# A change to a kernel

A Trainium2 kernel in raw Bass. Each change is traced through the code before it is run; then its result is given, and at the end why.

## The inputs

From the reference program:

~~~python
D_MODEL = 1024
BATCH = 1
SEQ = 512
DEPTH = 1
DEC_BATCH = 1
DEC_SEQ = 32
PAST_LEN = 128
CHUNK = 64
WINDOW = 128
WIN_CHUNKS = WINDOW // CHUNK
BAND = (WIN_CHUNKS + 1) * CHUNK
D_MIX = D_MODEL
HEAD_DIM = 64
N_HEADS = 8
N_KV_HEADS = 2
GQA_GROUP = N_HEADS // N_KV_HEADS
D_ATTN = N_HEADS * HEAD_DIM
D_KV = N_KV_HEADS * HEAD_DIM
D_CONV = D_MIX - D_ATTN
CONV_WIDTH = 3
D_FF = 2816
D_PLE = 256
RMS_EPS = 1e-6
ATTN_SCALE = HEAD_DIM ** -0.5
Q_END = D_ATTN
K_END = Q_END + D_KV
V_END = K_END + D_KV
B_END = V_END + D_CONV
C_END = B_END + D_CONV
D_IN = C_END + D_CONV
kernel_name = 'hymba_swa_sink_shortconv_macaron_ple_step'
_drawn_inputs = setup_inputs
def setup_inputs(seed: int = 0) -> dict:
    key = jax.random.key(seed)
    ks = iter(jax.random.split(key, 40))
    nrm = lambda shape, scale=1.0: jax.random.normal(next(ks), shape, jnp.float32) * scale
    gain = lambda dim: 1.0 + nrm((DEPTH, dim), 0.01)
    return {
        'x_prompt': nrm((BATCH, SEQ, D_MODEL)),
        'x_sample': nrm((DEC_BATCH, DEC_SEQ, D_MODEL)),
        'cache_attn_k': nrm((DEPTH, DEC_BATCH, WINDOW, N_KV_HEADS, HEAD_DIM)),
        'cache_attn_v': nrm((DEPTH, DEC_BATCH, WINDOW, N_KV_HEADS, HEAD_DIM)),
        'cache_conv': nrm((DEPTH, DEC_BATCH, CONV_WIDTH - 1, D_CONV)),
        'p_prompt': nrm((DEPTH, BATCH, SEQ, D_PLE)),
        'p_sample': nrm((DEPTH, DEC_BATCH, DEC_SEQ, D_PLE)),
        'norm_ffn1_pre': gain(D_MODEL),
        'w_ffn1_gate_up': nrm((DEPTH, D_MODEL, 2 * D_FF), D_MODEL ** -0.5),
        'w_ffn1_down': nrm((DEPTH, D_FF, D_MODEL), D_FF ** -0.5),
        'norm_ffn1_post': gain(D_MODEL),
        'norm_mix_pre': gain(D_MODEL),
        'w_in': nrm((DEPTH, D_MODEL, D_IN), D_MODEL ** -0.5),
        'conv_w': nrm((DEPTH, CONV_WIDTH, D_CONV), CONV_WIDTH ** -0.5),
        'attn_sinks': nrm((DEPTH, N_HEADS), 0.5),
        'norm_attn_out': gain(D_ATTN),
        'norm_conv_out': gain(D_CONV),
        'w_out': nrm((DEPTH, D_MIX, D_MODEL), D_MIX ** -0.5),
        'norm_mix_post': gain(D_MODEL),
        'norm_ffn2_pre': gain(D_MODEL),
        'w_ffn2_gate_up': nrm((DEPTH, D_MODEL, 2 * D_FF), D_MODEL ** -0.5),
        'w_ffn2_down': nrm((DEPTH, D_FF, D_MODEL), D_FF ** -0.5),
        'norm_ffn2_post': gain(D_MODEL),
        'norm_ple_pre': gain(D_MODEL),
        'w_ple_gate': nrm((DEPTH, D_MODEL, D_MODEL), D_MODEL ** -0.5),
        'w_ple_proj': nrm((DEPTH, D_PLE, D_MODEL), D_PLE ** -0.5),
        'norm_ple_post': gain(D_MODEL),
    }
def setup_inputs(seed=0):
    import zlib
    import numpy as np
    out = dict(_drawn_inputs(seed))
    spreads = {}
    factors = {'norm_ffn1_pre': 5.996,
     'norm_ffn1_post': 8.0,
     'norm_mix_pre': 3.765,
     'attn_sinks': 64.0,
     'norm_attn_out': 198.06,
     'norm_conv_out': 198.196,
     'norm_mix_post': 46.658,
     'norm_ffn2_pre': 197.291,
     'norm_ffn2_post': 200.0,
     'norm_ple_pre': 171.639,
     'norm_ple_post': 200.0,
     'cache_conv': 4.669}
    for name, (base, spread) in spreads.items():
        noise = np.random.default_rng([zlib.crc32(name.encode()), seed]).standard_normal(out[name].shape)
        drawn = base * np.exp(spread * noise) if base else spread * noise
        out[name] = __import__('jax').numpy.asarray(drawn.astype(out[name].dtype))
    for name, factor in factors.items():
        out[name] = (out[name] * factor).astype(out[name].dtype)
    return out
~~~

## The kernel

This version passes the check below. Parts that the changes do not touch are left out, as marked.

~~~python
from contextlib import ExitStack
import concourse.bass as bass
from concourse import mybir
F32 = mybir.dt.float32
F32R = mybir.dt.float32r
ALU = mybir.AluOpType
ACT = mybir.ActivationFunctionType
AX_X = mybir.AxisListType.X
P = 128
SLOTS = 4
MAXK = 11
A, B = 0, 1
def encoder_layer(nc, t):
    SEQ, D = t["x_prompt"].shape[1:]
    DEC = t["x_sample"].shape[1]
    T = SEQ + DEC
    HT = T // 2
    KD = D // P
    FF = t["w_ffn1_down"].shape[1]
    KF = FF // P
    WINDOW = t["cache_attn_k"].shape[2]
    KP = t["p_prompt"].shape[3] // P
    DA = t["norm_attn_out"].shape[1]
    KA = DA // P
    CHUNK, DH = 64, 64
# ... lines 26 to 28 left out
    TB = SEQ - HT
    XT = SEQ // P + 1
    VE = DA + 2 * P
    assert KF == 2 * MAXK and KD + KP <= MAXK and WINDOW == P and D == 2 * DA and KD == 8 and KA == 4
    MIX = ["k", "v", "q0", "q1", "q2", "q3", "c0", "x0", "c1", "x1", "b0", "b1",
# ... lines 34 to 41 left out
    for name, n, un, kt in STAGES:
        C0[name], U0[name] = chunks, units
        chunks, units = chunks + n, units + un
# ... lines 45 to 49 left out
    DOWN_GROUPS = KD // 2
    LEAD = 3
    slot_of = [(c + (2 if c >= C0["mix"] + MIX.index("b2") else 0)) % SLOTS for c in range(NCHUNK)]
    before = [max([b for b in range(c) if slot_of[b] == slot_of[c]], default=None) for c in range(NCHUNK)]
# ... lines 54 to 61 left out
    PAIRS = [(i, h) for g in range(0, NCL, 2) for h in (0, 1) for i in range(g, min(g + 2, NCL))]
# ... lines 63 to 67 left out
    BLOCK = {1: (0, 0), 2: (0, 1), 7: (1, 2), 5: (1, 3), 6: (2, 4), 3: (2, 5), 4: (3, 6)}
# ... lines 69 to 81 left out
    FFN = {"up1": 0, "down1": 0, "up2": 1, "down2": 1}
# ... lines 83 to 86 left out
    SUM0 = {"start": 0, "down1": 2, "mix": 6, "out": 10, "down2": 14, "ple": 18}
# ... lines 88 to 90 left out
    TASKS = [(c, p) for p in range(2) for c in range(NCH)] + [("sample", 0)]
    NTASK = len(TASKS)
    MIX_ATTN0 = 10
    ctx = ExitStack()
    with ctx:
# ... lines 96 to 106 left out
        rpre = sb("rpre", [P, 2, HT])
# ... lines 108 to 118 left out
        X_LO = WEIGHTS + 2 * SLOTS * MAXK * P * 4
# ... lines 120 to 127 left out
        y_down = at(X_LO, ("y_down", [P, KD, T], F32))
# ... lines 129 to 145 left out
        zq, cv, cinp, ac, zk, rs, den = at(
# ... lines 147 to 149 left out
        (m_hi, zv, v_band, probs, probs_t, k_cache, v_cache, k_new, k_own, v_own, conv_rows, conv_new, rmix, ssm,
         sinks, sink, nsink, mx, nm, se, es) = at(
# ... lines 152 to 156 left out
             ("rmix", [P, 2, HT], F32), ("ssm", [P, 4, HT], F32),
             ("sinks", [P, 8], F32), ("sink", [P, 3, 2], F32), ("nsink", [P, 3, 2], F32),
             ("mx", [P, 2, 2], F32), ("nm", [P, 2, 2], F32), ("se", [P, 2, 2], F32), ("es", [P, 2, 2], F32))
        y_out = at(UPPER + 20 * TILE, ("y_out", [P, KD, T], F32))
        pT_hi, pT_lo, y_ple, p_tok, out_tok, y_gain, rms_tok, rstd_tok = at(
            LOWER, ("pT_hi", [P, 2 * KP, T], F32R), ("pT_lo", [P, 2 * KP, T], F32R), ("y_ple", [P, KD, T], F32),
            ("p_tok", [P, XT, T], F32), ("out_tok", [P, XT, D], F32), ("y_gain", [P, KD, T], F32),
# ... lines 164 to 170 stand in the diff
            if stage_of[c][:2] != "up":
                return w_split[:, slot_of[c], part, 0:width_of[c], :]
            return w_up3[:, part] if slot_of[c] == 3 else w_up[:, slot_of[c], part]
        def x_high(ci, k, h):
            t, k = (x_hi_up, k) if ci in (0, 2) else (x_hi_a, k) if k < KD - 2 else (x_hi_b, k - (KD - 2))
            return t[:, k, h * HT:(h + 1) * HT]
        def x_low(ci, k, h):
            return (x_lo_up if ci in (0, 2) else x_lo)[:, k, h * HT:(h + 1) * HT]
# ... lines 179 to 202 left out
        x_in = [sem(f"x_in{i}") for i in range(XT)]
# ... lines 204 to 207 left out
        first_squared, squared, summed, sum_done = sem("first_squared"), sem("squared"), sem("summed"), sem("sum_done")
        rooted, inverted = sem("rooted"), sem("inverted")
# ... lines 210 to 227 left out
        scored, max_made, neg_max, sink_arg = sem("scored"), sem("max_made"), sem("neg_max"), sem("sink_arg")
        exp_made, den_made, den_inv, probs_ready = sem("exp_made"), sem("den_made"), sem("den_inv"), sem("probs_ready")
        turned_p, probs_turned, pv_done, attn_ready = sem("turned_p"), sem("probs_turned"), sem("pv_done"), sem("attn_ready")
        m_scaled, m_hi_made, m_ready = sem("m_scaled"), sem("m_hi_made"), sem("m_ready")
        p_turned, p_hi_made, p_ready = sem("p_turned"), sem("p_hi_made"), sem("p_ready")
# ... lines 233 to 235 left out
        MIX_UNITS = [(m, h) for g in range(0, len(MIX), 4) for h in (A, B)
# ... lines 237 to 242 left out
        def task_keys(d):
            c = TASKS[d][0]
            return WINDOW + DEC if c == "sample" else min(c + 1, 3) * CHUNK
# ... lines 246 to 294 left out
        def psum(n):
            return bank[:, n % 4, 0:HT]
        def half(tile, k, h):
            return tile[:, k, h * HT:(h + 1) * HT]
# ... lines 299 to 308 stand in the diff
            return (misc[:, 0:2], misc[:, 2:4], misc[:, 0:2], misc[:, 2:4], bank[:, 0:2])[tt]
        TOKEN_SUMS = [((0, 1), misc[:, 3]), ((2, 3, 4), bank[:, 3])]
        def sum_place(n):
            return 2 * (n % 2) if SUM0["mix"] <= n < SUM0["out"] else SUM_HALF[n]
        def sum_bank(n):
            return misc[:, sum_place(n), 0:HT]
        block = ctx.enter_context(nc.Block())
        @block.sync
        def _(sp):
# ... lines 318 to 341 left out
            def load_short(cs):
                for c in cs:
                    wait_raw(c)
                    for dst, src in chunk_loads(c):
                        sp.dma_start(dst, src).then_inc(w_loaded[slot_of[c]], 16)
            def load_gains():
                rows = "a (k p) -> (a k) p"
                for name in ("norm_ffn1_post", "norm_mix_pre", "norm_mix_post", "norm_ffn2_pre", "norm_ffn2_post",
                             "norm_ple_pre", "norm_ple_post"):
                    sp.dma_start(g_rows[COL[name]:COL[name] + KD, :], t[name].rearrange(rows, p=P)).then_inc(g_in, 16)
                for name, n, src in (("norm_conv_out", KA, t["norm_conv_out"].rearrange(rows, p=P)),
                                     ("conv_w", 3 * KA, t["conv_w"].rearrange("a j (k p) -> (a j k) p", p=P)),
                                     ("cache_conv", 2 * KA, t["cache_conv"].rearrange("a b j (k p) -> (a b j k) p", p=P))):
                    sp.dma_start(g_rows[COL[name]:COL[name] + n, :], src).then_inc(g_in, 16)
# ... lines 356 to 365 left out
            sp.dma_start(x_tok[0:DEC, XT - 1, :], t["x_sample"][0]).then_inc(x_in[XT - 1], 16)
            for s, d in (("up1", "down1"), ("up2", "down2")):
# ... lines 368 to 374 left out
                if s == "up1":
                    mix, flat, rows = C0["mix"], "a b w g d -> (a b w) (g d)", "a b j (k p) -> (a b j k) p"
                    load_short(range(mix, mix + SLOTS))
                    sp.wait_ge(unit_done, U0["mix"])
                    for name, dst in (("k", k_cache), ("v", v_cache)):
                        sp.dma_start(dst[:], t[f"cache_attn_{name}"][0, 0].rearrange("w g d -> w (g d)")).then_inc(cache_in, 16)
# ... lines 381 to 396 left out
            sp.dma_start(p_tok[0:DEC, XT - 1, 0:KP * P], t["p_sample"][0, 0]).then_inc(p_in, 16)
            load_short(range(C0["ple"] + SLOTS, NCHUNK))
            for tt in range(XT):
                dst = t["y_prompt"][0, tt * P:(tt + 1) * P, :] if tt < XT - 1 else t["y_sample"][0]
                for part in range(2):
                    cols = slice(part * D // 2, (part + 1) * D // 2)
                    sp.wait_ge(out_made, 2 * tt + part + 1)
                    sp.dma_start(dst[:, cols], out_tok[0:token_tile(tt), tt, cols]).then_inc(stored, 16)
            sp.wait_ge(stored, 16 * 2 * XT)
            sp.wait_ge(state_moved, 16 * 2)
        @block.gpsimd
        def _(pool):
# ... lines 409 to 414 left out
            def add(s, dst, first, i=0, per=0):
# ... lines 416 to 419 left out
                if first:
                    nc.gpsimd.tensor_copy(dst, sq[:, s % 2, :]).then_inc(summed, 1)
                else:
                    pool.wait_ge(summed, i * per + s)
                    nc.gpsimd.tensor_tensor(dst, dst, sq[:, s % 2, :], ALU.add).then_inc(summed, 1)
# ... lines 425 to 453 left out
            last_group(groups(SQ0["down1"], 2, DOWN_GROUPS), 2)
            pool.wait_ge(unit_done, U0["mix"])
# ... lines 456 to 466 left out
            last_group(groups(SQ0["down2"], 2, DOWN_GROUPS), 2)
# ... lines 468 to 471 left out
        def _(act):
# ... lines 473 to 485 left out
            def root(n, size):
                act.wait_ge(sum_done, n + 1)
                nc.scalar.activation(sum_bank(n), sum_bank(n), ACT.Sqrt, bias=eps[:], scale=1.0 / size)\
                    .then_inc(rooted, 1)
            def high(ci, k, h):
# ... lines 491 to 582 left out
            def evacuate(u, y_tile, s, i=0):
                act.wait_ge(unit_done, i * 4 + (u + 1))
                square(psum(u), s, i, 4).then_inc(squared, 1)
                nc.scalar.activation(y_tile, psum(u), ACT.Copy).then_inc(y_ready, 1)
# ... lines 587 to 595 left out
            def p_hi(n):
                act.wait_ge(p_turned, n + 1)
                for dst, src in p_parts(pT_hi, n):
                    i = nc.scalar.activation(dst, src, ACT.Copy)
                i.then_inc(p_hi_made, 1)
            def last_group(c, step, ci, s_a, n0, with_p=False):
                step(A, 0), step(A, 1)
                root(n0, D)
# ... lines 604 to 614 stand in the diff
                root(n0 + 2, D)
            def up_stage(n, s, d, ci, s_b, n_pre):
                c0 = C0[s]
                chain(ci, B, s_b, {} if ci else {2: lambda: root(0, D)})
                up_gate(s, 0)
                up_gate(s, 1)
                root(n_pre, D)
# ... lines 622 to 644 left out
            def down_stage(s, ci):
                g0, s0, n0, last, n = C0[s], SQ0[s], SUM0[s], DOWN_GROUPS - 1, FFN[s]
                for g in range(H_EARLY, len(H_GROUPS)):
                    hidden_hi(n, A, g)
                split_hi(g0 + 2), split_hi(g0 + 3)
                for g in range(len(H_GROUPS)):
                    hidden_hi(n, B, g)
                def step(i):
                    return lambda h, j: evacuate(U0[s] + 2 * h + j, half(y_down, i * 2 + j, h), s0 + 2 * h + j, i)
                group(g0, step(0))
                with act.Fori(1, last) as i:
                    group(g0, step(i), i)
                sl = s0 + 4 * last
                def last_step(h, j):
                    evacuate(U0[s] + 4 * last + 2 * h + j, half(y_down, 2 * last + j, h), sl + h * (2 + KD) + j)
                last_group(g0 + 4 * last, last_step, ci, sl + 2, n0, s == "down2")
# ... lines 661 to 664 left out
            for k in range(KD):
                if k % 2:
                    act.wait_ge(x_turned, k + 1)
                    nc.scalar.activation(r[:, k, 0:SEQ], misc[:, k % 4, :], ACT.Copy).then_inc(r_loaded_act, 1)
# ... lines 669 to 676 left out
            up_stage(0, "up1", "down1", 0, KD, 1)
            down_stage("down1", 1)
            def mix_first():
                chain(1, B, SQ0["mix"] - KD)
                root(SUM0["down1"] + 3, D)
            def softmax_exp(d):
# ... lines 683 to 689 stand in the diff
            def copy_probs(d):
                act.wait_ge(turned_p, d + 1)
                segs = segments(d)
                for n, (_, rows, place, _) in enumerate(segs):
                    a = nc.scalar.activation(
                        probs_t[0:rows, d % 2, 2 * place:2 * place + 2, :],
                        bT[0:rows, 2 * place * P:(2 * place + 2) * P].rearrange("p (g q) -> p g q", g=2), ACT.Copy)
                a.then_inc(probs_turned, 1)
            def mix_squares(first, last):
                for j in range(first, last):
                    n, k = MIX_SQUARES[j]
                    h, kind = divmod(n, 2)
                    if kind:
                        act.wait_ge(z_ready, MIX_UNITS.index((f"b{k}", h)) + 1)
                    else:
                        act.wait_ge(attn_ready, TASKS_A if h == A else NTASK)
                    square(half(ac, kind * KA + k, h), SQ0["mix"] + j).then_inc(squared, 1)
# ... lines 707 to 720 left out
            nc.scalar.activation(v_band[:, 0:4, :], bS.rearrange("p (m c) -> p m c", m=4), ACT.Copy).then_inc(band_ready, 1)
            act.wait_ge(turned_v, 2)
            nc.scalar.activation(v_band[:, 4:7, :], bT[:, 0:3 * P].rearrange("p (m c) -> p m c", m=3), ACT.Copy)
            nc.scalar.activation(v_band[0:CHUNK, 7, :], bT[0:CHUNK, 3 * P:4 * P], ACT.Copy).then_inc(band_ready, 1)
# ... lines 725 to 728 left out
            nc.scalar.activation(k_own[:], bS[0:DEC, 3 * P:4 * P], ACT.Copy).then_inc(band_ready, 1)
# ... lines 730 to 757 left out
            nc.scalar.activation(conv_new[:], bT[0:4 * KA, 0:P], ACT.Copy).then_inc(conv_out, 1)
# ... lines 759 to 802 left out
            def token_roots(k):
                act.wait_ge(sum_done, SUM0["ple"] + k + 1)
                tiles, columns = TOKEN_SUMS[k]
                whole = [tt for tt in tiles if tt < XT - 1]
                i = nc.scalar.activation(rms_tok[:, whole[0]:whole[-1] + 1], columns[:, 0:len(whole)], ACT.Sqrt,
                                         bias=eps[:], scale=1.0 / D)
                if XT - 1 in tiles:
                    i = nc.scalar.activation(rms_tok[0:DEC, XT - 1:XT], columns[0:DEC, len(whole):len(whole) + 1],
                                             ACT.Sqrt, bias=eps[0:DEC], scale=1.0 / D)
                i.then_inc(tok_rooted, 1)
            ple_gate(0)
            chain(3, B, SQ0["ple"] - KD)
# ... lines 815 to 822 stand in the diff
                    token_roots(0)
                if g == 2 * DOWN_GROUPS - 1:
                    nc.scalar.activation(rms_tok[:, XT:XT + 1], eps[:], ACT.Sqrt)
# ... lines 826 to 834 left out
        def _(dve):
# ... lines 836 to 839 left out
            def invert(n, dst):
                dve.wait_ge(rooted, n + 1)
                nc.vector.reciprocal(dst, sum_bank(n)).then_inc(inverted, 1)
                dve.wait_ge(inverted, n + 1)
            def chain_r(ci, h, y, n, after={}):
                post, e0 = CHAIN[ci][0], 16 * (ci - 1) + 8 * h
                def scale(k):
                    nc.vector.tensor_tensor(half(y, k, h), sum_bank(n), half(y, k, h), ALU.mult).then_inc(y_scaled, 1)
                invert(n, sum_bank(n))
                scale(0)
                for k in range(KD):
                    if k + 1 < KD:
                        scale(k + 1)
                    dve.wait_ge(y_scaled, e0 + k + 1)
                    nc.vector.scalar_tensor_tensor(half(r, k, h), half(y, k, h), gain(post, k), half(r, k, h),
                                                   ALU.mult, ALU.add).then_inc(r_ready, 1)
                    if k in after:
                        after[k]()
            def chain_lo(ci, h, ks=range(KD)):
                for k in ks:
                    dve.wait_ge(x_hi_made, 16 * ci + 8 * h + k + 1)
                    nc.vector.scalar_tensor_tensor(x_low(ci, k, h), half(r, k, h), gain(CHAIN[ci][1], k),
                                                   x_high(ci, k, h).bitcast(F32), ALU.mult, ALU.subtract)\
                        .then_inc(x_ready, 1)
# ... lines 864 to 884 left out
            def token_block(n, i):
                dst, a, b, op = ((4, t_raw[:, 0], x12[:], ALU.subtract), (3, x12[:], t_raw[:, 5], ALU.subtract),
# ... lines 887 to 890 left out
                nc.vector.tensor_tensor(t_raw[:, dst], a, b, op).then_inc(t_made[n], 1)
# ... lines 892 to 1026 left out
            def p_lo(n):
                dve.wait_ge(p_hi_made, n + 1)
                for (dst, src), (hi, _) in zip(p_parts(pT_lo, n), p_parts(pT_hi, n)):
                    i = nc.vector.tensor_tensor(dst, src, hi.bitcast(F32), ALU.subtract)
                i.then_inc(p_ready, 1)
            def last_group(c, ci, y, n0, with_p=False):
                def splits():
# ... lines 1034 to 1045 stand in the diff
                if ci == 2:
                    chain_lo(ci, A)
                elif not with_p:
                    chain_lo(ci, A, range(KD // 2, KD))
            def down_stage(s, ci):
                g0, last, n = C0[s], DOWN_GROUPS - 1, FFN[s]
                for g in range(H_EARLY, len(H_GROUPS)):
                    hidden_lo(n, A, g)
                split_lo(g0 + 2), split_lo(g0 + 3)
                for g in range(len(H_GROUPS)):
                    hidden_lo(n, B, g)
                second_half(g0)
                with dve.Fori(1, last) as i:
                    second_half(g0, None, i)
                last_group(g0 + 4 * last, ci, y_down, SUM0[s], s == "down2")
            def rest_of_gains():
                rest = slice(KD, nrows)
                dve.wait_ge(turned_g, 2)
                nc.vector.tensor_copy(gT[:, rest], misc[:, 2, rest]).then_inc(g_made, 1)
# ... lines 1065 to 1077 left out
            for k in range(0, KD, 2):
                dve.wait_ge(x_turned, k + 1)
                nc.vector.tensor_copy(r[:, k, 0:SEQ], misc[:, k % 4, :]).then_inc(r_loaded, 1)
# ... lines 1081 to 1097 left out
            def evacuate(v):
                (tile, h), u = MIX_UNITS[v], U0["mix"] + v
# ... lines 1100 to 1102 left out
                if kind == "v":
                    nc.vector.tensor_tensor(zv[:, h * HT:(h + 1) * HT], ps, scale, ALU.mult).then_inc(z_ready, 1)
                    return
                if kind == "q":
# ... lines 1107 to 1115 left out
                    for a, b, dst in pieces:
                        src, by = ps[:, a:b], scale[:, a:b]
                        if len(dst.shape) == 3:
                            src, by = (z.rearrange("p (c n) -> p c n", n=CHUNK) for z in (src, by))
# ... lines 1120 to 1123 left out
                if kind in "xb":
# ... lines 1125 to 1127 left out
                    dve.wait_ge(z_part, count["part"])
                if kind == "x":
                    dve.wait_ge(z_ready, MIX_UNITS.index((f"c{j}", h)) + 1)
                if kind == "b":
                    dve.wait_ge(conv_step, count[f"cv{j}{h}"])
                for n, (a, b) in enumerate(ranges):
# ... lines 1134 to 1141 left out
                    if kind == "x":
                        dst = cinp[:, j, token + pad:token + pad + b - a]
                        i = nc.vector.tensor_tensor(dst, dst, tmp[:, a:b], ALU.mult)
                    if kind == "b":
                        src = cv[:, j, token + pad - 2:token + pad - 2 + b - a]
                        i = nc.vector.tensor_tensor(ac[:, KA + j, token:token + b - a], src, tmp[:, a:b], ALU.mult)
                i.then_inc(z_ready, 1)
                if kind == "x":
# ... lines 1150 to 1153 left out
                    dst = cv[:, j, a:a + n]
                    for tap in range(3):
                        src, w = cinp[:, j, a + tap:a + tap + n], gain("conv_w", tap * KA + j)
                        if tap == 0:
                            i = nc.vector.tensor_scalar(dst, src, w, None, ALU.mult)
                        else:
                            dve.wait_ge(conv_step, count["conv"])
                            i = nc.vector.scalar_tensor_tensor(dst, src, w, dst, ALU.mult, ALU.add)
                        i.then_inc(conv_step, 1)
                        count["conv"] += 1
# ... lines 1164 to 1171 stand in the diff
                    .then_inc(neg_max, 1)
                dve.wait_ge(neg_max, d + 1)
                nc.vector.tensor_tensor(se[:, b, :], sink[:, p, :], nm[:, b, :], ALU.add).then_inc(sink_arg, 1)
            def softmax_scale(d):
                b, n = d % 2, task_keys(d)
                dve.wait_ge(exp_made, d + 1)
# ... lines 1178 to 1185 left out
            def attention_out(d):
                c, p = TASKS[d]
                dve.wait_ge(pv_done, d + 1)
                if c == "sample":
                    dst = ac[:, 0:KA, SEQ:T]
                else:
                    dst = ac[:, 2 * p:2 * p + 2, c * CHUNK:(c + 1) * CHUNK]
                nc.vector.tensor_copy(dst, bO[:, 0:P].rearrange("p (t n) -> p t n", n=dst.shape[2]))\
                    .then_inc(attn_ready, 1)
            def mix_scale(n):
                h, kind = divmod(n, 2)
                invert(SUM0["mix"] + n, rmix[:, kind, :])
                for k in range(KA):
                    src = half(ac, kind * KA + k, h)
                    nc.vector.tensor_tensor(src, src, rmix[:, kind, :], ALU.mult).then_inc(m_scaled, 1)
# ... lines 1201 to 1208 left out
            def sinks_by_row():
                dve.wait_ge(sink_in, 16)
                for e in range(2):
                    rows = slice(e * DH, (e + 1) * DH)
# ... lines 1213 to 1215 left out
                for q in range(4):
                    rows = slice(q * DEC, (q + 1) * DEC)
                    nc.vector.tensor_copy(sink[rows, 2, :], sinks[rows, q:8:4]).then_inc(sinks_made, 1)
                dve.wait_ge(sinks_made, 6)
                nc.vector.tensor_scalar(nsink[:], sink[:], -1.0, None, ALU.mult).then_inc(sinks_made, 1)
                dve.wait_ge(sinks_made, 7)
            c0 = C0["mix"]
# ... lines 1223 to 1235 stand in the diff
                if v < 8 and v >= 4:
                    split_lo(c0 + SLOTS + v % 4)
                if v > 8 and (v - 1) % 8 >= 4 and v <= 32:
                    split_lo(c0 + SLOTS + 4 * ((v - 1) // 8) + (v - 1) % 4)
                if v == 32:
                    for s, at in enumerate((SEQ, T + 2)):
# ... lines 1242 to 1271 left out
            def ple_mul(g):
                i, h = PLE_UNITS[g]
                for m in range(2):
                    u = U0["ple"] + 4 * g + 2 + m
                    dve.wait_ge(gate_act, PAIR0["ple"] + 2 * g + m + 1)
                    dve.wait_ge(unit_done, u + 1)
                    nc.vector.tensor_tensor(half(y_ple, 2 * i + m, h), psum(u), tG[:, m, :], ALU.mult).then_inc(h_made, 1)
# ... lines 1279 to 1288 left out
            def finish(tt):
# ... lines 1290 to 1292 left out
                for part in range(2):
                    out = out_tok[0:n, tt, part * D // 2:(part + 1) * D // 2]
                    nc.vector.scalar_tensor_tensor(out, out_banks(tt)[0:n, part, :], rstd_tok[0:n, tt:tt + 1], out,
# ... lines 1296 to 1303 stand in the diff
            invert(SUM0["down2"] + 3, rpre[:, B, :])
            for g in range(2, 2 * DOWN_GROUPS):
                ple_gate(g)
                ple_mul(g)
# ... lines 1308 to 1317 left out
        def _(pe):
            def product(u, tiles, hooks=None, marks=None):
                n = len(tiles)
                for k, (c, kk, hi, lo) in enumerate(tiles):
# ... lines 1322 to 1326 left out
                    mm = nc.tensor.matmul(psum(u), wl, hi, start=False, stop=(k == n - 1))
                    if marks and k in marks:
                        mm.then_inc(marks[k], 1)
                mm.then_inc(unit_done, 1)
            def all_sums(n, size=None):
                pe.wait_ge(summed, SUMMED[n])
# ... lines 1333 to 1341 stand in the diff
                for k in ks:
                    wait(k)
                    if k in hooks:
                        hooks[k]()
                    for u, c, ready in pair:
                        if k == 0:
                            ready()
                        for part in (0, 1):
                            nc.tensor.matmul(psum(u), chunk_part(c, part)[:, k, :], high(k, h),
                                             start=(k == 0 and part == 0), stop=False)
            def lo_pass(u, c, low, h, wait=None):
                for k in range(KD):
                    if wait:
                        wait(k)
# ... lines 1356 to 1369 stand in the diff
                    if n in hooks_lo:
                        hooks_lo[n]()
            def x_tiles(ci, c, h):
# ... lines 1373 to 1383 left out
            def seven(n, s):
                for j, p in SEVEN:
                    split, place = BLOCK[p]
# ... lines 1387 to 1408 left out
                    for k in range(4):
# ... lines 1410 to 1413 left out
                        mm = nc.tensor.matmul(out, lo[:, k, :], x_h, start=False, stop=(k == 3), skip_group_check=True)
                    mm.then_inc(product_done[n], 1)
            def up_stage(n, s, ci, hooks_hi, second, n_pre, after_b=lambda: None):
                for h in (A, B):
                    units = [(U0[s] + 2 * p + m, C0[s] + 2 * PAIRS[p][0] + m, lambda p=p, m=m: up_ready(s, p, m))
                             for p in (2 * h, 2 * h + 1) for m in range(2)]
                    if h == A:
# ... lines 1421 to 1427 stand in the diff
                    for m in range(2):
                        up_ready(s, p, m)
                        product(U0[s] + 2 * p + m, x_tiles(ci, C0[s] + 2 * PAIRS[p][0] + m, PAIRS[p][1]))
# ... lines 1431 to 1452 left out
            def down_stage(s, n, hooks_b):
                last = DOWN_GROUPS - 1
                down_group(s, 0, n)
                with pe.Fori(1, last) as i:
                    down_group(s, i, n)
                down_group(s, last, n, hooks_b)
            def turn(dst, src, n=P):
                return nc.tensor.transpose(dst, src, ident[0:n, 0:n])
            pe.wait_ge(consts, 4)
            pe.wait_ge(g_first_in, 16)
            turn(bank[:, 0, 0:KD], g_rows[0:KD, :], KD).then_inc(turned_g, 1)
            for k in range(KD):
                if k >= 4:
                    pe.wait_ge(r_loaded_act if k % 2 else r_loaded, (k - 4) // 2 + 1)
                for i in range(XT - 1):
                    if k == 0:
                        pe.wait_ge(x_in[i], 16)
                    tr = turn(misc[:, k % 4, i * P:(i + 1) * P], x_tok[:, i, k * P:(k + 1) * P])
                tr.then_inc(x_turned, 1)
            pe.wait_ge(x_in[XT - 1], 16)
            for k in range(KD):
                tr = turn(bank[:, 3, k * DEC:(k + 1) * DEC], x_tok[0:DEC, XT - 1, k * P:(k + 1) * P], DEC)
            tr.then_inc(x_turned, 1)
            def turn_gains():
                pe.wait_ge(g_in, 16 * 12)
                turn(misc[:, 2, 0:nrows], g_rows[:], nrows).then_inc(turned_g, 1)
# ... lines 1479 to 1497 stand in the diff
                if d:
                    pe.wait_ge(probs_turned, d)
                for first, rows, place, _ in segments(d):
                    for g in range(2):
                        at = (2 * place + g) * P
                        tr = turn(bT[0:rows, at:at + P], probs[:, d % 2, g, first:first + rows])
                tr.then_inc(turned_p, 1)
            def weigh(d):
                pe.wait_ge(probs_turned, d + 1)
# ... lines 1507 to 1514 stand in the diff
                mm.then_inc(pv_done, 1)
            def turn_kv(part):
                if part == 0:
                    pe.wait_ge(z_ready, 8)
                    for m in range(4):
                        tr = turn(bS[:, m * P:(m + 1) * P], zv[:, m * CHUNK:m * CHUNK + P])
                    tr.then_inc(turned_v, 1)
                    for m in range(4, 7):
                        tr = turn(bT[:, (m - 4) * P:(m - 3) * P], zv[:, m * CHUNK:m * CHUNK + P])
                    turn(bT[0:CHUNK, 3 * P:4 * P], zv[:, 7 * CHUNK:SEQ]).then_inc(turned_v, 1)
                else:
# ... lines 1526 to 1530 left out
                    turn(bS[0:DEC, 3 * P:4 * P], zk[:, SEQ + WINDOW:SEQ + WINDOW + DEC]).then_inc(turned_v, 1)
            def mix_ready(v):
                tile, h = MIX_UNITS[v]
                if h == A:
                    pe.wait_ge(lo_made, split_no[C0["mix"] + MIX.index(tile)])
                if v < 4:
                    pe.wait_ge(y_ready, Y0["down1"] + 2 * KD - 3 + v)
                else:
                    pe.wait_ge(z_ready, v - 3)
# ... lines 1540 to 1548 stand in the diff
                if v in (8, 9):
                    turn_kv(v - 8)
                d = v - MIX_ATTN0
# ... lines 1552 to 1564 stand in the diff
                    pe.wait_ge(rows_made, 1)
                    pe.wait_ge(probs_turned, NTASK)
                    turn(bT[0:4 * KA, 0:P], conv_rows[:].rearrange("p s r k -> p (s r k)")).then_inc(conv_turned, 1)
            def out_ready(v):
                if v % 8 < 4:
                    pe.wait_ge(lo_made, split_no[C0["out"] + v // 8 * 4 + v % 4])
                if v < 4:
                    pe.wait_ge(z_ready, len(MIX_UNITS) - 3 + v)
# ... lines 1573 to 1577 left out
            for v in range(2 * KD):
                i, h, pos = v // 8, v % 8 // 4, v % 4
                if i == 0 and pos == 0:
                    units = [(U0["out"] + w, C0["out"] + w % 4, lambda w=w: out_ready(w)) for w in range(v, v + 4)]
                    hooks = {6: lambda: all_sums(SUM0["mix"] + 3)} if h == A else {}
                    hi_pass(units[0:2], m_high, h, lambda k: pe.wait_ge(m_hi_made, 8 * h + k + 1), hooks)
                    hi_pass(units[2:4], m_high, h, lambda k: None)
                    for n, (u, c, _) in enumerate(units):
                        lo_pass(u, c, lambda k, h: half(m_lo, k, h), h, None if n else lambda k: pe.wait_ge(
                            m_ready, 8 * h + k + 1))
                if i:
                    out_ready(v)
                    c = C0["out"] + 4 + pos
# ... lines 1591 to 1610 stand in the diff
                if h == A and pos < 2:
                    pe.wait_ge(lo_made, split_no[C0["ple"] + 2 * i + pos])
                if v < 4:
                    pe.wait_ge(y_ready, Y0["down2"] + 2 * KD - 3 + v)
                else:
                    pe.wait_ge(g_scaled if pos < 2 else h_made, PAIR0["ple"] + 2 * (g - 1) + pos % 2 + 1)
            def turn_r(tt):
                n = token_tile(tt)
                if tt == 0:
                    pe.wait_ge(p_ready, KP + 1)
                else:
                    pe.wait_ge(r_tok_made, tt)
                pe.wait_ge(r_ready, 16 * 3)
                for k in range(KD):
                    tr = turn(misc[0:n, 2 + k // 4, k % 4 * P:(k % 4 + 1) * P], r[:, k, tt * P:tt * P + n])
                tr.then_inc(r_turned, 1)
            def turn_y(tt, ks):
                n, last = token_tile(tt), ks[-1] == KD - 1
                if ks[0] == 0:
                    if tt == 1:
                        pe.wait_ge(r_tok_made, XT)
# ... lines 1632 to 1637 left out
                for k in ks:
                    tr = turn(out_banks(tt)[0:n, k // 4, k % 4 * P:(k % 4 + 1) * P], y_gain[:, k, tt * P:tt * P + n])
                if last:
                    tr.then_inc(y_turned, 1)
            def token_sums(k):
                pe.wait_ge(summed, SUMMED[SUM0["ple"] + k])
                if k == 0:
                    pe.wait_ge(r_tok_made, XT)
# ... lines 1646 to 1648 left out
                for c, tt in enumerate(tiles):
                    n = token_tile(tt)
                    mm = nc.tensor.matmul(columns[0:n, c:c + 1], ssq[:].rearrange("p h t -> p (h t)")[:, tt * P:tt * P + n],
                                          ones[:, 0:1], start=True, stop=True)
                mm.then_inc(sum_done, 1)
            for g, (i, h) in enumerate(PLE_UNITS):
# ... lines 1655 to 1662 stand in the diff
                    for m, (u, c, ready) in enumerate(gates):
                        ready()
                        product(u, x_tiles(3, c, h),
# ... lines 1666 to 1672 stand in the diff
                if g == 7:
                    turn_y(2, range(KD - 2)), turn_y(3, range(KD - 2))
                for m in range(2):
                    v, c = 4 * g + 2 + m, C0["ple"] + 2 * i + m
                    ple_ready(v)
                    product(U0["ple"] + v, [(c, KD + k, pT_hi[:, 2 * k + h, 0:HT], pT_lo[:, 2 * k + h, 0:HT])
                                            for k in range(KP)])
# ... lines 1680 to 1707 left out
~~~

## The check

Each version is built for the chip and then run in the instruction-level simulator with its race detector on. The run must end, and the outputs must be finite and agree with the reference within bounds. A version can fail by a data race, a semaphore race, a deadlock, NaN or inf, wrong values, a read of memory that it has not written, or a refusal by the build. The simulator fills memory that was never written with NaN and refuses most reads of bytes that still belong to an earlier tile. The race detector takes semaphore waits and drains, with what follows from them, as order. Queue order serves between TensorE's matmuls and transposes, except in the row-tile case below; on another engine it does not order a compute instruction's write after an earlier compute instruction's read, whatever the distance. It also counts as data races, when nothing orders them, two engines on one PSUM bank and 32-partition quadrant, reads included; two matmuls from different row tiles of one tiling mode into one bank and quadrant; and two Pool instructions in which different Q7 cores both read or both write the same 16 partitions, the cores being counted from each operand's start partition. A wait on an engine's compute instruction covers its earlier compute instructions. Most reads of SBUF or PSUM bytes last written under another tensor's name are refused, padding included.

## Change 1, to the kernel above

~~~diff
--- before.py
+++ after.py
@@ -164,7 +164,9 @@
             ("rms_tok", [P, XT + 1], F32), ("rstd_tok", [P, XT], F32))
         bank = ctx.enter_context(nc.psum_tensor("bank", [P, 4, 512], F32))
         misc = ctx.enter_context(nc.psum_tensor("misc", [P, 4, 512], F32))
-        bO, bS, bT = misc[:, 1, :], misc[:, 2, :], misc[:, 3, :]
+        bO, bS, bT = misc[:, 2, :], misc[:, 2, :], misc[:, 3, :]
+        scores_at = misc[:, 0:2, 0:3 * CHUNK]
+        p_rest = misc[:, 1, 0:KP * DEC]
         def chunk_raw(c):
             return (raw_up if stage_of[c][:2] == "up" else raw)[:, slot_of[c], 0:width_of[c], :]
         def chunk_part(c, part):
@@ -299,10 +301,11 @@
         def gain(name, k):
             return gT[:, COL[name] + k:COL[name] + k + 1]
         def p_parts(dst, n):
-            if n == KP:
-                src = misc[:, 2, 0:KP * DEC].rearrange("p (k n) -> p k n", k=KP)
+            if n == 0:
+                src = p_rest.rearrange("p (k n) -> p k n", k=KP)
                 return [(dst[:].rearrange("p (k h) t -> p h k t", h=2)[:, B, :, TB:HT], src)]
-            return [(dst[:, 2 * n, 0:HT], misc[:, 2 + n, 0:HT]), (dst[:, 2 * n + 1, 0:TB], misc[:, 2 + n, HT:SEQ])]
+            k = n - 1
+            return [(dst[:, 2 * k, 0:HT], misc[:, 2 + k, 0:HT]), (dst[:, 2 * k + 1, 0:TB], misc[:, 2 + k, HT:SEQ])]
         def token_tile(tt):
             return P if tt < XT - 1 else DEC
         def out_banks(tt):
@@ -604,11 +607,11 @@
                 split_hi(c + SLOTS)
                 chain(ci, A, s_a, {3: lambda: split_hi(c + SLOTS + 1)})
                 if with_p:
-                    p_hi(0), p_hi(1)
+                    p_hi(0)
                 step(B, 0)
                 split_hi(c + SLOTS + 2)
                 if with_p:
-                    p_hi(2)
+                    p_hi(1), p_hi(2)
                 step(B, 1)
                 split_hi(c + SLOTS + 3)
                 root(n0 + 1, D)
@@ -683,7 +686,7 @@
                 b, n = d % 2, task_keys(d)
                 act.wait_ge(neg_max, d + 1)
                 for g in range(2):
-                    nc.scalar.activation(probs[:, b, g, 0:n], bS[:, g * 192:g * 192 + n], ACT.Exp,
+                    nc.scalar.activation(probs[:, b, g, 0:n], scores_at[:, g, 0:n], ACT.Exp,
                                          bias=nm[:, b, g:g + 1], scale=SCALE, accum_out=rs[:, b, g:g + 1])
                 act.wait_ge(sink_arg, d + 1)
                 nc.scalar.activation(es[:, b, :], se[:, b, :], ACT.Exp).then_inc(exp_made, 1)
@@ -815,8 +818,8 @@
             ple_square(0)
             ple_gate(1)
             ple_square(1)
+            root(SUM0["down2"] + 3, D)
             copy_r(0)
-            root(SUM0["down2"] + 3, D)
             for g in range(2, 2 * DOWN_GROUPS):
                 ple_gate(g)
                 if g == 6:
@@ -1034,12 +1037,12 @@
                     split_lo(c + SLOTS), split_lo(c + SLOTS + 1)
                 chain_r(ci, A, y, n0, {3: splits} if ci == 2 else {KD - 1: splits})
                 if with_p:
-                    p_lo(0), p_lo(1)
+                    p_lo(0)
                     chain_lo(ci, A, range(0, KD // 2))
                 split_lo(c + SLOTS + 2)
                 if with_p:
-                    p_lo(2)
                     chain_lo(ci, A, range(KD // 2, KD))
+                    p_lo(1), p_lo(2)
                 elif ci != 2:
                     chain_lo(ci, A, range(0, KD // 2))
                 split_lo(c + SLOTS + 3)
@@ -1164,8 +1167,8 @@
                     count[f"cv{j}{h}"] = count["conv"]
             def softmax_max(d):
                 b, n, p = d % 2, task_keys(d), 2 if TASKS[d][0] == "sample" else TASKS[d][1]
-                dve.wait_ge(scored, 2 * d + 2)
-                nc.vector.reduce_max(mx[:, b, :], bS[:, 0:384].rearrange("p (g s) -> p g s", g=2)[:, :, 0:n], AX_X)\
+                dve.wait_ge(scored, d + 1)
+                nc.vector.reduce_max(mx[:, b, :], scores_at[:, :, 0:n], AX_X)\
                     .then_inc(max_made, 1)
                 dve.wait_ge(max_made, d + 1)
                 nc.vector.scalar_tensor_tensor(nm[:, b, :], mx[:, b, :], -SCALE, nsink[:, p, :], ALU.mult, ALU.min)\
@@ -1223,13 +1226,12 @@
             chain_r(1, B, y_down, SUM0["down1"] + 1, {1: lambda: invert(SUM0["down1"] + 2, rpre[:, A, :]),
                                                       2: lambda: evacuate(0), 3: lambda: evacuate(1),
                                                       5: lambda: (evacuate(2), evacuate(3))})
-            for v in range(3, len(MIX_UNITS)):
+            chain_lo(1, B)
+            invert(SUM0["down1"] + 3, rpre[:, B, :])
+            for v in range(4, len(MIX_UNITS)):
                 d = v - MIX_ATTN0
-                if v > 3:
-                    evacuate(v)
-                if v == 3:
-                    chain_lo(1, B)
-                    invert(SUM0["down1"] + 3, rpre[:, B, :])
+                evacuate(v)
+                if v == 8:
                     sinks_by_row()
                 if 0 <= d < NTASK:
                     softmax_max(d)
@@ -1296,8 +1298,7 @@
                                                    ALU.mult, ALU.add).then_inc(out_made, 1)
             invert(SUM0["down2"] + 1, rpre[:, A, :])
             ple_gate(0)
-            chain_r(3, B, y_down, SUM0["down2"] + 2)
-            ple_mul(0)
+            chain_r(3, B, y_down, SUM0["down2"] + 2, {2: lambda: ple_mul(0)})
             ple_gate(1)
             chain_lo(3, B)
             ple_mul(1)
@@ -1333,9 +1334,13 @@
                 last = [m for m in range(n) if sum_place(m) == sum_place(n)]
                 if last:
                     pe.wait_ge(inverted, last[-1] + 1)
+                if n == SUM0["down2"] + 2:
+                    pe.wait_ge(p_ready, 1)
                 k = n - SUM0["mix"]
+                if k == 0:
+                    pe.wait_ge(exp_made, NTASK)
                 if k == 1:
-                    pe.wait_ge(exp_made, NTASK)
+                    pe.wait_ge(attn_ready, NTASK)
                 src = ssm[:, k, :] if 0 <= k < 4 else ssq[:, SUM_HALF[n], :]
                 nc.tensor.matmul(sum_bank(n), ones[:], src, start=True, stop=True).then_inc(sum_done, 1)
             def hi_pass(pair, high, h, wait, hooks={}, ks=range(KD)):
@@ -1356,14 +1361,15 @@
                     mm = nc.tensor.matmul(psum(u), chunk_part(c, 0)[:, k, :], low(k, h),
                                           start=False, stop=(k == KD - 1))
                 mm.then_inc(unit_done, 1)
-            def first_units(units, ci, h, hooks_hi={}, hooks_lo={}, second={}, lead=KD):
+            def first_units(units, ci, h, hooks_hi={}, hooks_lo={}, second={}, lead=KD, between=lambda: None):
                 def high(k, h):
                     return x_high(ci, k, h)
                 def arrived(k):
                     pe.wait_ge(x_hi_made, 16 * ci + 8 * h + k + 1)
                 hi_pass(units[0:2], high, h, arrived, hooks_hi, range(0, lead))
                 hi_pass(units[2:4], high, h, lambda k: None, second, range(0, lead))
-                hi_pass(units, high, h, arrived, {**hooks_hi, **second}, range(lead, KD))
+                hi_pass(units, high, h, arrived, {}, range(lead, KD))
+                between()
                 for n, (u, c, _) in enumerate(units):
                     lo_pass(u, c, lambda k, h: x_low(ci, k, h), h,
                             None if n else lambda k: pe.wait_ge(x_ready, 16 * ci + 8 * h + k + 1))
@@ -1421,7 +1427,7 @@
                         first_units(units, ci, A, hooks_hi, {}, second)
                     else:
                         if ci:
-                            first_units(units, ci, B, {}, {1: lambda: all_sums(n_pre)}, {}, LEAD)
+                            first_units(units, ci, B, lead=LEAD, between=lambda: all_sums(n_pre))
                         else:
                             first_units(units, ci, B, {2: lambda: all_sums(n_pre)}, {0: after_b})
                 for p in range(4, 2 * NCL):
@@ -1479,19 +1485,20 @@
             up_stage(0, "up1", 0, {}, {2: lambda: all_sums(0)}, 1, turn_gains)
             n0 = SUM0["down1"]
             down_stage("down1", 0, {0: {5: lambda: all_sums(n0)}})
-            def scores(d, g):
+            def scores(d):
                 c, p = TASKS[d]
-                if g:
-                    pe.wait_ge(scored, 2 * d + 1)
-                elif d:
+                if d:
                     pe.wait_ge(exp_made, d)
-                rows = slice(g * DH, (g + 1) * DH)
-                if c == "sample":
-                    q, keys = zq[rows, KA * SEQ:KA * T], zk[rows, SEQ:SEQ + WINDOW + DEC]
                 else:
-                    q = zq[rows, (2 * c + p) * P:(2 * c + p + 1) * P]
-                    keys = zk[rows, max(c - 2, 0) * CHUNK:(c + 1) * CHUNK]
-                mm = nc.tensor.matmul(bS[:, g * 192:g * 192 + task_keys(d)], q, keys, start=True, stop=True)
+                    pe.wait_ge(inverted, SUM0["mix"])
+                for g in range(2):
+                    rows = slice(g * DH, (g + 1) * DH)
+                    if c == "sample":
+                        q, keys = zq[rows, KA * SEQ:KA * T], zk[rows, SEQ:SEQ + WINDOW + DEC]
+                    else:
+                        q = zq[rows, (2 * c + p) * P:(2 * c + p + 1) * P]
+                        keys = zk[rows, max(c - 2, 0) * CHUNK:(c + 1) * CHUNK]
+                    mm = nc.tensor.matmul(scores_at[:, g, 0:task_keys(d)], q, keys, start=True, stop=True)
                 mm.then_inc(scored, 1)
             def turn_probs(d):
                 pe.wait_ge(probs_ready, d + 1)
@@ -1507,8 +1514,8 @@
                 if d:
                     pe.wait_ge(attn_ready, d)
                 segs = segments(d)
-                for g in range(2):
-                    for n, (_, rows, place, values) in enumerate(segs):
+                for n, (_, rows, place, values) in enumerate(segs):
+                    for g in range(2):
                         mm = nc.tensor.matmul(bO[g * DH:(g + 1) * DH, 0:P], values[:, g * DH:(g + 1) * DH],
                                               probs_t[0:rows, d % 2, 2 * place + g, :],
                                               start=(n == 0), stop=(n == len(segs) - 1))
@@ -1540,9 +1547,9 @@
             for h in (A, B):
                 units = [(U0["mix"] + v, C0["mix"] + v % 4, lambda v=v: mix_ready(v)) for v in range(4 * h, 4 * h + 4)]
                 if h == A:
-                    first_units(units, 1, A, {5: lambda: (all_sums(n0 + 1), all_sums(n0 + 2))})
+                    first_units(units, 1, A, second={0: lambda: (all_sums(n0 + 1), all_sums(n0 + 2))})
                 else:
-                    first_units(units, 1, B, {}, {1: lambda: all_sums(n0 + 3)}, {}, LEAD)
+                    first_units(units, 1, B, lead=LEAD, between=lambda: all_sums(n0 + 3))
             for v, (tile, h) in list(enumerate(MIX_UNITS))[8:]:
                 mix_ready(v)
                 product(U0["mix"] + v, x_tiles(1, C0["mix"] + MIX.index(tile), h))
@@ -1552,13 +1559,11 @@
                 if d == 0:
                     pe.wait_ge(band_ready, 3)
                 if 0 <= d < NTASK:
-                    scores(d, 0)
+                    scores(d)
                 if 1 <= d <= NTASK:
                     turn_probs(d - 1)
                 if 2 <= d < NTASK + 2:
                     weigh(d - 2)
-                if 0 <= d < NTASK:
-                    scores(d, 1)
                 if v in (30, 34, 35):
                     all_sums(SUM0["mix"] + (30, 34, 35).index(v))
                 if v == 33:
@@ -1591,20 +1596,17 @@
                     product(U0["out"] + v, [(c, k, half(m_hi, k, h), half(m_lo, k, h)) for k in range(KD)],
                             {6: lambda: all_sums(n1)} if v == 12 else None)
             up_stage(1, "up2", 2, {}, {0: lambda: all_sums(n1 + 1), 2: lambda: all_sums(n1 + 2)}, n1 + 3)
-            def turn_p(part):
+            def turn_p():
                 pe.wait_ge(p_in, 32)
-                if part < KP:
+                for k in range(KP):
+                    tr = turn(p_rest[:, k * DEC:(k + 1) * DEC], p_tok[0:DEC, XT - 1, k * P:(k + 1) * P], DEC)
+                tr.then_inc(p_turned, 1)
+                for part in range(KP):
                     for i in range(XT - 1):
                         tr = turn(misc[:, 2 + part, i * P:(i + 1) * P], p_tok[:, i, part * P:(part + 1) * P])
                     tr.then_inc(p_turned, 1)
-                    return
-                pe.wait_ge(p_ready, 1)
-                for k in range(KP):
-                    tr = turn(misc[:, 2, k * DEC:(k + 1) * DEC], p_tok[0:DEC, XT - 1, k * P:(k + 1) * P], DEC)
-                tr.then_inc(p_turned, 1)
             n2 = SUM0["down2"]
-            down_stage("down2", 1, {0: {5: lambda: all_sums(n2), 20: lambda: (turn_p(0), turn_p(1))},
-                                        1: {13: lambda: turn_p(2)}})
+            down_stage("down2", 1, {0: {5: lambda: all_sums(n2), 20: turn_p}})
             def ple_ready(v):
                 g, pos = divmod(v, 4)
                 i, h = PLE_UNITS[g]
@@ -1655,8 +1657,10 @@
                 gates = [(U0["ple"] + 4 * g + m, C0["ple"] + 2 * i + m, lambda v=4 * g + m: ple_ready(v)) for m in range(2)]
                 if i == 0:
                     hi_pass(gates, lambda k, h: x_high(3, k, h), h, lambda k: pe.wait_ge(x_hi_made, 48 + 8 * h + k + 1),
-                            {2: lambda: all_sums(n2 + 1), 6: lambda: all_sums(n2 + 2)} if h == A else
-                            {2: lambda: all_sums(n2 + 3)})
+                            {2: lambda: all_sums(n2 + 1), 6: lambda: all_sums(n2 + 2)} if h == A else {})
+                    if h == B:
+                        turn_r(0)
+                        all_sums(n2 + 3)
                     for n, (u, c, _) in enumerate(gates):
                         lo_pass(u, c, lambda k, h: x_low(3, k, h), h, None if n else lambda k: pe.wait_ge(x_ready, 48 + 8 * h + k + 1))
                 else:
@@ -1666,7 +1670,7 @@
                                 {6: lambda: token_sums(0)} if g == 6 and m else None)
                 if g == 0:
                     pe.wait_ge(p_ready, KP + 1)
-                if 1 <= g <= XT:
+                if 2 <= g <= XT:
                     turn_r(g - 1)
                 if g == 6:
                     turn_y(0, range(KD)), turn_y(1, range(KD))
~~~

### Trace

1. The hunks, in order.
- `bO` moves from misc bank 1 to bank 2. `scores_at` covers columns 0:192 of banks 0 and 1. `p_rest` is bank 1, columns 0:64.
- `p_parts`: index 0 is now the decode remainder, and 1 and 2 are the prompt parts.
- ACT `last_group`: `p_hi(0)` comes first, with `p_hi(1), p_hi(2)` after `step(B, 0)`.
- `softmax_exp` reads `scores_at`.
- ACT PLE: `root(SUM0["down2"] + 3)` moves ahead of `copy_r(0)`.
- DVE `last_group`: `p_lo` is reordered.
- `softmax_max`: waits `scored` at d+1 and reads two banks.
- DVE mix loop: starts at 4, and `sinks_by_row` moves to v == 8.
- DVE PLE: `ple_mul(0)` moves inside `chain_r`.
- `all_sums`: new waits on `p_ready`, `exp_made` and `attn_ready`.
- `first_units`/`up_stage`: gain `between`.
- `scores` does both heads at once; `weigh` swaps its loops.
- Mix hooks move; `turn_p` is merged; `turn_r(0)` and sum 17 move within PLE.

2. Scores. The removed `pe.wait_ge(scored, 2 * d + 1)` kept apart two matmuls whose operands start at partitions 0 and 64, two row tiles, in one bank. Now g=0 writes bank 0 and g=1 writes bank 1, so the conflict of row tiles has no shared bank. Widths run from 64 to 192, and the sample takes 128+32=160, which fits. One increment per task sits on the g=1 matmul. The Trainium skill states that matmuls complete in program order, so `scored >= d + 1` covers both. For d=1, `pe.wait_ge(exp_made, 1)` follows exp(0), which followed `neg_max` and so the max read. For d=16 the wait is 16, likewise.

3. Who held banks 0 and 1 before d=0? Sums 2 to 5, which have `sum_place` from `SUM_HALF`, used as a half index of `ssq`, hence 0 or 1. The wait is `inverted >= SUM0["mix"]` = 6, met by `invert(SUM0["down1"] + 3)` = index 5. That stands in the DVE stream after `chain_r(1, B, ...)`, whose `scale` reads the sum bank, so those reads are covered. DVE reaches the invert before v=4, and PE waits at v=10, so there is no cycle.

4. After the scores: mix sums have places 2*(n%2): n=6 and 8 in bank 0, n=7 and 9 in bank 2. Sum 6 at v=30 waits `exp_made` 17, and the last scores are d=16 at v=26. Sum 7 at v=34 waits `attn_ready` 17, when every read of `bO` in bank 2 is done. weigh(16) is issued at v=28, and sum 8, at v=35, needs the same attention outputs through `mix_squares`. The DVE line calling `attention_out` is left out; no printed line puts it behind unit 35.

5. `bO` now shares bank 2 with `bS`. `turn_kv` writes `bS` at v=8 and 9, and ACT copies it out. `pe.wait_ge(band_ready, 3)` at d=0 precedes weigh(0) at v=12. The third printed `band_ready` increment is the copy of `k_own` from `bS`, and it covers the earlier ACT copies. `weigh` waits `attn_ready >= d` before overwriting.

6. `weigh` order: does g=1's start clear g=0's bits with the group open? g=0 writes partitions 0:64 and g=1 64:128. The Trainium skill's PSUM page makes the zero region bank × written quadrants, and groups in different quadrants are independent. All operands printed start at partition 0 on the probs side. The numbers stay right; whether the check tracks groups per quadrant is not printed.

7. The p path. `turn_p` runs at hook 20 of unit 0 of half B in the last down2 group. `p_turned` 1 is bank 1, 2 is bank 2, 3 is bank 3, which fits `p_parts` 0, 1, 2. `p_lo(n)` waits `p_hi_made` n+1, so ACT and DVE never read one bank together. Bank 1's next writer is the first half-B sum: DVE uses down2+2 for `chain_r(3, B)`, so index 16, and that one waits `p_ready >= 1`. Sums 14 and 15 are half A, bank 0. Bank 1's earlier user, sum 13, fed the B hidden path that PE already waited for. `p_rest` is written before `p_hi(0)` reads it, with pT columns 240:272 as before.

8. Could `p_hi(0)` before `step(B, 0)` block? The hook lies inside the first B product, and PE needs `p_in` and h tiles there, which do not depend on ACT passing `p_hi(0)`; hidden_hi for B was issued earlier in `down_stage`. The B unit's weights come from splits already issued. PE proceeds, so this ends. `split_lo(c + SLOTS + 2)` matches ACT's split after `step(B, 0)`.

9. Mix start. In `second={0: ...}` sums 3 and 4 run before units 2 and 3 call `mix_ready`. They need ACT's y and r squares, not the low passes. `evacuate(0)` at k=2 of chain_r needs unit 0, done after sum 3; sum 3 precedes it on PE. In half B, units 6 and 7 need evacuations 2 and 3 at k=5; x_high for k<3 is available by then. Then `between` issues sum 5 after all eight x_high; the low passes need `chain_lo(1, B)`, ahead of invert 5 on DVE. No cycle. For A, `lead=KD` leaves `range(8, 8)` empty, so dropping hooks there loses nothing. `sinks_by_row` at v=8 precedes softmax at v=10.

10. PLE order. DVE does `ple_gate(1)` before `chain_lo(3, B)`, so g=1 must be an A unit with i≠0, and the first B unit is g=2. There PE does hi_pass, `turn_r(0)` (p_ready 3, r_ready 48), sum 17. ACT has finished chain(3, B). Then ACT root 17 and `copy_r(0)`; `turn_r(1)` at g=2 waits for `r_tok_made` 1. `range 2 <= g <= XT` gives turn_r 1 to 4, so all five occur once. Sum 17 waits for inverted 17 and, through r_ready, for all scales of bank 1.

11. `ple_mul(0)` inside `chain_r` at k=2 needs g=0 products on PE, which precede any B gate, and `gate_act`, which ACT gives before chain(3, B). Does `y_ple` alias `y_down`, still read for k>=3? The offsets are left out. Formerly the write followed those reads with no wait on their increment, and an alias would already have raced, as DVE queue order does not cover write after read.

12. Weighing: every moved bank has a wait for its former reader, and no cycle was found. The riskiest new access is weigh(0) into bank 2, closed by `band_ready` 3, together with sum 7 there, closed by `attn_ready` 17. The interleaved groups in `weigh` leave a small risk. The forecast is that it passes.

Verdict before the run: it passes the check (chance of passing: 83 in 100).

### Result

The version passed the check. It also gave the right result on a Trainium2 chip.

## Why change 1 passed

A near version failed with a data race:

~~~text
PsumBankConflict: PSUM bank conflict (core 0): PE WRITE(misc) and the earlier DVE READ(misc) both use PSUM bank 5, partitions 0-31, and nothing orders them: the earlier instruction is DVE instruction #980 and engine PE is only synchronized with DVE instructions through #966.
Prior Instruction I-5413 : DVE TensorTensor wait:S[p_hi_made]>=3 out=[dt.float32r@pT_lo_set+784:[[2176, 128], [1088, 2], [1, 32]]] in=[dt.float32@misc_set+896:[[2048, 128], [1, 64]], dt.float32@pT_hi_set+784:[[2176, 128], [1088, 2], [1, 32]]] op=AluOpType.subtract  update:S[p_ready]++1
[cut]
~~~

From that version to this one:

~~~diff
--- before.py
+++ after.py
@@ -167,5 +167,5 @@
         bO, bS, bT = misc[:, 2, :], misc[:, 2, :], misc[:, 3, :]
         scores_at = misc[:, 0:2, 0:3 * CHUNK]
-        p_rest = misc[:, 1, 3 * P:3 * P + KP * DEC]
+        p_rest = misc[:, 1, 0:KP * DEC]
         def chunk_raw(c):
             return (raw_up if stage_of[c][:2] == "up" else raw)[:, slot_of[c], 0:width_of[c], :]
@@ -302,8 +302,9 @@
             return gT[:, COL[name] + k:COL[name] + k + 1]
         def p_parts(dst, n):
-            if n == KP:
+            if n == 0:
                 src = p_rest.rearrange("p (k n) -> p k n", k=KP)
                 return [(dst[:].rearrange("p (k h) t -> p h k t", h=2)[:, B, :, TB:HT], src)]
-            return [(dst[:, 2 * n, 0:HT], misc[:, 2 + n, 0:HT]), (dst[:, 2 * n + 1, 0:TB], misc[:, 2 + n, HT:SEQ])]
+            k = n - 1
+            return [(dst[:, 2 * k, 0:HT], misc[:, 2 + k, 0:HT]), (dst[:, 2 * k + 1, 0:TB], misc[:, 2 + k, HT:SEQ])]
         def token_tile(tt):
             return P if tt < XT - 1 else DEC
@@ -606,8 +607,10 @@
                 split_hi(c + SLOTS)
                 chain(ci, A, s_a, {3: lambda: split_hi(c + SLOTS + 1)})
+                if with_p:
+                    p_hi(0)
                 step(B, 0)
                 split_hi(c + SLOTS + 2)
                 if with_p:
-                    p_hi(0), p_hi(1), p_hi(2)
+                    p_hi(1), p_hi(2)
                 step(B, 1)
                 split_hi(c + SLOTS + 3)
@@ -1035,9 +1038,10 @@
                 chain_r(ci, A, y, n0, {3: splits} if ci == 2 else {KD - 1: splits})
                 if with_p:
+                    p_lo(0)
                     chain_lo(ci, A, range(0, KD // 2))
                 split_lo(c + SLOTS + 2)
                 if with_p:
                     chain_lo(ci, A, range(KD // 2, KD))
-                    p_lo(0), p_lo(1), p_lo(2)
+                    p_lo(1), p_lo(2)
                 elif ci != 2:
                     chain_lo(ci, A, range(0, KD // 2))
@@ -1331,4 +1335,6 @@
                 if last:
                     pe.wait_ge(inverted, last[-1] + 1)
+                if n == SUM0["down2"] + 2:
+                    pe.wait_ge(p_ready, 1)
                 k = n - SUM0["mix"]
                 if k == 0:
@@ -1591,16 +1597,15 @@
                             {6: lambda: all_sums(n1)} if v == 12 else None)
             up_stage(1, "up2", 2, {}, {0: lambda: all_sums(n1 + 1), 2: lambda: all_sums(n1 + 2)}, n1 + 3)
-            def turn_p(part):
+            def turn_p():
                 pe.wait_ge(p_in, 32)
-                if part < KP:
+                for k in range(KP):
+                    tr = turn(p_rest[:, k * DEC:(k + 1) * DEC], p_tok[0:DEC, XT - 1, k * P:(k + 1) * P], DEC)
+                tr.then_inc(p_turned, 1)
+                for part in range(KP):
                     for i in range(XT - 1):
                         tr = turn(misc[:, 2 + part, i * P:(i + 1) * P], p_tok[:, i, part * P:(part + 1) * P])
                     tr.then_inc(p_turned, 1)
-                    return
-                for k in range(KP):
-                    tr = turn(p_rest[:, k * DEC:(k + 1) * DEC], p_tok[0:DEC, XT - 1, k * P:(k + 1) * P], DEC)
-                tr.then_inc(p_turned, 1)
             n2 = SUM0["down2"]
-            down_stage("down2", 1, {0: {5: lambda: all_sums(n2), 20: lambda: (turn_p(0), turn_p(1), turn_p(2))}})
+            down_stage("down2", 1, {0: {5: lambda: all_sums(n2), 20: turn_p}})
             def ple_ready(v):
                 g, pos = divmod(v, 4)
~~~

The easiest place to break was PSUM bank 1 of `misc`, which this change gives a new tenant: `p_rest`, the transposed decode remainder. The next writer of that bank is PE's sum at index `SUM0["down2"] + 2` = 16. The inherited waits in `all_sums` cover only the bank's previous sum (`inverted`) and the squares (`summed`); neither says that DVE has read `p_rest`.

The line that closes it is `if n == SUM0["down2"] + 2: pe.wait_ge(p_ready, 1)`. `p_lo(0)` now handles `p_rest` first, and its increment of `p_ready` comes after ACT's copy too, since it waits `p_hi_made`.

The near version shows what this prevents. Its message names a DVE subtract with `wait:S[p_hi_made]>=3` that reads `misc` at 896 (column 384 of bank 1, the old `p_rest`) and increments `p_ready`: `p_lo(2)`, last of the three. PE was synchronized with DVE only through #966, while the read was #980. The PE writer is not named; it is likely sum 16. The passing version moves that piece to index 0 on PE, ACT and DVE and adds the wait. The deciding rule, one bank and quadrant with reads included, is in the message, and the Trainium skill's PSUM page agrees.

The trace in hindsight. Step 7 decided it: it named index 16 as bank 1's next writer and the wait `p_ready >= 1` that orders it after `p_lo(0)`.

Step 11 is false in "an alias would already have raced", taken for every k>=3. In `chain_r` the wait on `y_scaled` at k=7 is for `scale(7)`, which is issued after the reads of k=0 to 5, and a wait on an engine's compute instruction covers its earlier compute instructions. The old `ple_mul(0)` was therefore ordered after those reads, and only the reads of k=6 and 7 had no printed wait before it. An alias with k=3 to 5 would have been a new fault, since the write now comes before those reads. Its alias question rested on omitted offsets.

Step 4 also left sum 8 open, on an omitted DVE line; step 6 left open how the check treats the interleaved groups. The pass settles both, and the alias doubt, for the simulator; the chip run gave the right result.

To carry over. When a PSUM bank gains a new tenant, find the next writer of that bank and check that it waits for the tenant's last reader, even when the columns differ; a wait for the bank's older user does not cover it.
